# A change to a kernel

A Trainium2 kernel in raw Bass. Each change is traced through the code before it is run; then its result is given, and at the end why.

## The inputs

From the reference program:

~~~python
D_MODEL = 1024
BATCH = 1
SEQ = 512
DEPTH = 2
CTX_LEN = 256
GRID_W = 64
HEAD_DIM = 64
D_MIX = D_MODEL
GROUP_W = D_MIX // 4
Q_BLOCK = 128
ROPE_THETA = 10000.0
NORM_EPS = 1e-6
D_FF = 2816
MLA_HEADS = 4
MLA_Q_RANK = 256
MLA_KV_RANK = 128
MLA_NOPE = 64
MLA_ROPE = 32
MLA_V = 64
RWKV_HEADS = 4
RWKV_N = 64
RWKV_W_LORA = 32
RWKV_A_LORA = 32
RWKV_G_LORA = 64
RWKV_LNX_EPS = 64e-5
NA_HEADS = 4
NA_WIN_R = 8
NA_WIN_C = 16
GQA_Q_HEADS = 4
GQA_KV_HEADS = 2
MLA_COLS = MLA_Q_RANK + MLA_KV_RANK + MLA_ROPE
RWKV_COLS = 3 * GROUP_W + 2 * RWKV_W_LORA + 2 * RWKV_A_LORA + RWKV_G_LORA
NA_COLS = 3 * GROUP_W
GQA_COLS = (GQA_Q_HEADS + 2 * GQA_KV_HEADS) * HEAD_DIM
N_IN_COLS = MLA_COLS + RWKV_COLS + NA_COLS + GQA_COLS
MIX_SPLITS = [MLA_COLS, MLA_COLS + RWKV_COLS, MLA_COLS + RWKV_COLS + NA_COLS]
kernel_name = 'hybrid_parallel_group_diffusion_trunk'
~~~

The reference program's inputs, by name, type and shape:

~~~text
x: float32 [1, 512, 1024]
c: float32 [1, 1024]
ctx: float32 [1, 256, 1024]
c_ctx: float32 [1024]
w_mod: float32 [2, 1024, 9216]
b_mod: float32 [2, 9216]
norm_ffn1: float32 [2, 1024]
ffn1_w_gu: float32 [2, 1024, 5632]
ffn1_w_down: float32 [2, 2816, 1024]
norm_mix: float32 [2, 1024]
w_in: float32 [2, 1024, 2656]
w_out: float32 [2, 1024, 1024]
mla_q_norm: float32 [2, 256]
mla_kv_norm: float32 [2, 128]
mla_w_uq: float32 [2, 256, 384]
mla_w_ukv: float32 [2, 128, 512]
mla_qn: float32 [2, 96]
mla_kn: float32 [2, 96]
rwkv_shift: float32 [2, 2, 960]
rwkv_w0: float32 [2, 2, 256]
rwkv_w2: float32 [2, 2, 32, 256]
rwkv_a0: float32 [2, 2, 256]
rwkv_a2: float32 [2, 2, 32, 256]
rwkv_g2: float32 [2, 64, 256]
rwkv_k_k: float32 [2, 256]
rwkv_k_a: float32 [2, 256]
rwkv_r_k: float32 [2, 4, 64]
rwkv_lnx_g: float32 [2, 256]
rwkv_lnx_b: float32 [2, 256]
na_qn: float32 [2, 64]
na_kn: float32 [2, 64]
na_rpb: float32 [2, 4, 15, 31]
gqa_qn: float32 [2, 64]
gqa_kn: float32 [2, 64]
norm_ffn2: float32 [2, 1024]
ffn2_w_gu: float32 [2, 1024, 5632]
ffn2_w_down: float32 [2, 2816, 1024]
~~~

## The kernel

This version passes the check below. Parts that the changes do not touch are left out, as marked.

~~~python
from contextlib import ExitStack
import numpy as np
import concourse.bass as bass
from concourse import mybir
F32 = mybir.dt.float32
F32R = mybir.dt.float32r
ACT = mybir.ActivationFunctionType
ALU = mybir.AluOpType
AXX = mybir.AxisListType.X
P = 128
D_MODEL, SEQ, CTX, DEPTH, D_FF = 1024, 512, 256, 2, 2816
GRID_W, GRID_R, HEAD = 64, 8, 64
# ... lines 13 to 26 left out
G_DECAY = float(np.exp(-0.5))
MASKED = -1e30
U_QC, U_KV, U_KR, U_RW, U_WA, U_GD, U_NQ, U_NK, U_GQ, U_GK = 0, 2, 3, 4, 10, 11, 12, 14, 18, 20
# ... lines 30 to 40 left out
CONSTS = ["ident", "ones", "ones64", "center64", "rot_g", "rot_m", "ident2", "sel_sums", "spread_a", "spread_b", "spread_c"]
class Signal:
    def __init__(self, sem, first=0):
        self.sem, self.base = sem, first
    def at(self, n):
        return self.base + n
    def phase_end(self, n):
        self.base += n
def build_trunk(nc, A):
    with ExitStack() as ctx:
        start = (nc.sbuf_base + 63) // 64 * 64
        R_H = start
        R_N = R_H + KD * NT * 4
# ... lines 54 to 61 left out
        def at(name, shape, off, dt=F32):
            return nc.alloc_sbuf_tensor_at(name, shape, dt, offset=off)
# ... lines 64 to 69 left out
        TOK = NT * 4
# ... lines 71 to 73 left out
        mix = at("mix", [P, KD, NT], R_N)
# ... lines 75 to 86 left out
        K_ = {n: const[:, i, :] for i, n in enumerate(CONSTS)}
# ... lines 88 to 91 left out
        small = tmp("small", [P, 16])
# ... lines 93 to 98 left out
        gate, glu = out_sb
# ... lines 100 to 108 left out
        ps = ctx.enter_context(nc.psum_tensor("ps", [P, 8, 512], F32))
# ... lines 110 to 120 left out
        def sem(name, first=0):
# ... lines 122 to 148 left out
        EPS, LN_Q64, LN_Q96, EPS_KK, EPS_LNX, FOLD, LN_HALF, HALF_COL, HEAD_INV, HEAD_EPS, HEAD_LNC = 0, 1, 2, 3, 4, 5, 7, 8, 9, 10, 11
        STRIPES = 4
        SMALL = [1e-6, float(np.log(HEAD ** -0.5)), float(np.log(MLA_D ** -0.5)), 1e-12, 64e-5]
        def col(name, j=0, rows=slice(0, P)):
            a = COLS[name][0] + j
            return cols_all[rows, layer[0], a:a + 1]
# ... lines 155 to 278 left out
                    act.dma_start(small[:, :], A["small"]).then_inc(setup_loaded.sem, 16)
# ... lines 280 to 349 left out
        def gained_hi(act, tile, nt, mid=False):
            for span, w in tokens_of(nt):
                mm = act.activation(hn_hi[:, bass.ds(tile, 1), moved(span, mid)].rearrange("p a t -> p (a t)"),
                                    h[:, bass.ds(tile, 1), span].rearrange("p a t -> p (a t)"), ACT.Identity,
                                    scale=moda[:, w, bass.ds(tile, 1)])
# ... lines 355 to 365 left out
        def rstd_act(act, nt, half, mid=False):
            act.wait_ge(ms_ready.sem, ms_ready.at(1))
            act.activation(lnv[:, 0:nt].rearrange("p (a t) -> p a t", a=2), sum_view(nt), ACT.Ln,
                           bias=small[:, EPS:EPS + 1], scale=1.0 / D_MODEL).then_inc(ln_done.sem, 1)
            act.wait_ge(ln_done.sem, ln_done.at(1))
            for span in ([slice(0, nt)] if not mid else [LAT, CTXT]):
                mm = act.activation(rstd[:, moved(span, mid)], lnv[:, span], ACT.Exp, scale=-0.5,
                                    bias=small[:, LN_HALF:LN_HALF + 1] if half else 0.0)
# ... lines 374 to 423 left out
        def ffn(l, which, nt, following, mod_plan=None, more=True, fresh=False, nxt=None):
# ... lines 425 to 430 left out
            with nc.Block() as block:
# ... lines 432 to 460 left out
                def _(act):
# ... lines 462 to 470 left out
                    def gate_up(i, half, last):
# ... lines 472 to 477 left out
                        for span, w in tokens_of(nt):
                            mm = act.activation(gate[:, span], gate[:, span], ACT.Identity,
                                                bias=gate[:, nt + w:nt + w + 1])
# ... lines 481 to 655 left out
        def ffn_seven(l, which, following, mod_plan, fresh, nxt):
# ... lines 657 to 790 left out
            with nc.Block() as block:
# ... lines 792 to 1010 left out
                def _(dve):
# ... lines 1012 to 1015 left out
                    def gate_lo_made(n):
                        dve.wait_ge(slot_hi_ready.sem, slot_hi_ready.at(hi_at["gate", n]))
# ... lines 1018 to 1165 left out
                    def scaled(n, s):
                        dve.wait_ge(*product_at(n, ("gate", "up")[s]))
                        dve.tensor_tensor((gate, glu)[s][:, 0:NTX], plain_ps(n, s), rstd[:, 0:NTX], ALU.mult).then_inc(combined.sem, 1)
# ... lines 1169 to 1358 left out
        def in_proj(l, mj0, nt):
# ... lines 1360 to 1365 left out
            wide = [i for i in range(pairs) if i not in narrow]
# ... lines 1367 to 1372 left out
            with nc.Block() as block:
# ... lines 1374 to 1414 left out
                def _(dve):
# ... lines 1416 to 1419 left out
                    def scale(i, s):
# ... lines 1421 to 1457 left out
        def out_proj(l, nt, following, nxt, spread):
            pairs = KD // 2
            COND_BANKS = (4, 6)
            with nc.Block() as block:
# ... lines 1462 to 1471 left out
                def _(act):
                    split_hi(act, 0, KD, 0)
                    for k in range(KD):
                        act.activation(g_hi[:, k, 0:nt], mix[:, k, 0:nt], ACT.Copy).then_inc(mix_hi_ready.sem, 1)
# ... lines 1476 to 1531 left out
        bias = tmp("bias", [P, 4, 3, 256])
# ... lines 1533 to 1568 left out
        def qkv(l, nt):
# ... lines 1570 to 1572 left out
            slots = [psf[:, 1024 * i:1024 * i + NT] for i in range(3)]
# ... lines 1574 to 1580 left out
            Q = slice(0, nt)
# ... lines 1582 to 1608 left out
            with nc.Block() as block:
                @block.sync
                def _(sp):
                    sp.dma_start(rope[:, :, :], A["rope"]).then_inc(mix_loaded.sem, 16)
                    sp.dma_start(bias[:, :, :, :], A["bias"][l]).then_inc(mix_loaded.sem, 16)
# ... lines 1614 to 1616 left out
                def _(act):
                    def square(x, t):
# ... lines 1619 to 1622 left out
                        act.activation(hsq[b % N_HSQ][:, 0:t.shape[-1]], t, ACT.Square).then_inc(hsq_ready.sem, 1)
                    def q_nope(j, use, n):
# ... lines 1625 to 1630 left out
                        act.activation(q_mla[2 * j + 1][0:MLA_NOPE, Q], x[half(1), Q], ACT.Copy).then_inc(slot_freed[use % 3].sem, 1)
                    def k_nope(j, use, n):
# ... lines 1633 to 1635 left out
                        act.activation(kn_raw[j][:, :], x, ACT.Copy).then_inc(slot_freed[use % 3].sem, 1)
                    def rstds(rows, last, n):
                        t = Q if rows == QUERIES else slice(0, NT)
                        act.wait_ge(hsq_summed.sem, sums_until(last))
                        act.activation(head_ln[rows, t], sq_sums[rows, t], ACT.Ln, bias=small[rows, HEAD_EPS:HEAD_EPS + 1],
                                       scale=small[rows, HEAD_INV:HEAD_INV + 1]).then_inc(head_ln_done.sem, 1)
                        act.wait_ge(head_ln_done.sem, head_ln_done.at(n))
                        act.activation(rstd_rows[rows, t], head_ln[rows, t], ACT.Exp, scale=-0.5,
                                       bias=small[rows, HEAD_LNC:HEAD_LNC + 1]).then_inc(head_rstd_ready.sem, 1)
# ... lines 1645 to 1652 left out
                    act.activation(head_ln[:, :], slots[U_KV_SUM % 3], ACT.Ln, bias=small[:, EPS:EPS + 1],
                                   scale=1.0 / P).then_inc(slot_freed[U_KV_SUM % 3].sem, 1)
                    act.wait_ge(*freed(U_KV_SUM))
                    act.activation(kv_rstd[:, :], head_ln[:, :], ACT.Exp, scale=-0.5).then_inc(head_rstd_ready.sem, 1)
# ... lines 1657 to 1660 left out
                    act.activation(q_rope[:, Q], slots[U_QR % 3][:, Q], ACT.Copy, scale=col("mqr")).then_inc(slot_freed[U_QR % 3].sem, 1)
# ... lines 1662 to 1680 left out
                    for n, b in enumerate(TURNED_BY_ACT):
                        act.wait_ge(v_turned.sem, v_turned.at(b + 1))
                        dst, src = turned_out(b)
                        act.activation(dst, src, ACT.Copy).then_inc(slot_freed[U_TURN[b] % 3].sem, 1)
# ... lines 1685 to 1799 left out
                def _(dve):
                    def gained(x, t, g):
                        t = t[:, Q] if x in IN_QUERIES else t
                        dve.wait_ge(hsq_ready.sem, hsq_ready.at(sq_at[x] + 1))
                        dve.tensor_scalar(t, t, g, None, ALU.mult).then_inc(rope_gained.sem, 1)
# ... lines 1805 to 1823 left out
                    def values_out(use, n, t0):
                        dve.wait_ge(proj_ready.sem, proj_ready.at(n))
                        dve.tensor_copy(v_mla[:, t0:t0 + 3, :].rearrange("p a b -> p (a b)"),
                                        slots[use % 3]).then_inc(slot_freed[use % 3].sem, 1)
# ... lines 1828 to 1836 left out
                    dve.tensor_tensor(gain_pair[:, 1:2], col("mqn"), col("mkn"), ALU.mult).then_inc(gains_ready.sem, 1)
# ... lines 1838 to 1865 left out
                    dve.tensor_copy(head_rstd[:, 0:nt // P, :].rearrange("p t c -> p (t c)"),
                                    slots[U_STATS % 3][:, 0:nt // P * N_STAT]).then_inc(slot_freed[U_STATS % 3].sem, 1)
# ... lines 1868 to 1889 left out
        def attention(l, nt):
# ... lines 1891 to 1941 left out
            with nc.Block() as block:
                @block.tensor
                def _(pe):
# ... lines 1945 to 1966 left out
                    def weigh(n):
# ... lines 1968 to 1978 left out
                        pe.transpose(ps[:, 6 + n % 2, P:2 * P], sums_wide[:, n % 2, :], K_["ident"]).then_inc(pv_ready.sem, 1)
# ... lines 1980 to 2001 left out
                def _(act):
                    def exps(n, i):
# ... lines 2004 to 2006 left out
                        if scaled_by_act(n):
                            act.activation(stats[:, b:b + 1], stats[:, 12 + b:13 + b], ACT.Copy,
                                           scale=head_rstd[:, qt, stat:stat + 1]).then_inc(max_scaled.sem, 1)
# ... lines 2010 to 2014 left out
                        act.activation(probs[:, b, 0:nk], ps_s(n, i), ACT.Exp, bias=stats[:, b:b + 1],
                                       scale=head_rstd[:, qt, stat:stat + 1],
                                       accum_out=stats[:, 4 + b:5 + b]).then_inc(exp_ready[i].sem, 1)
                    def copy_first(n, i):
# ... lines 2019 to 2021 left out
                        copy_turned(n, i, 0, lambda o, x: act.activation(o, x, ACT.Copy)).then_inc(probs_t_ready[0].sem, 1)
                    def copy_sums(n):
# ... lines 2024 to 2026 left out
                        act.activation(sums_inv[:, n % 2, :], ps[:, 6 + n % 2, P:2 * P], ACT.Copy).then_inc(sums_spread.sem, 1)
                    for n in range(N + 2):
# ... lines 2029 to 2041 left out
                        if n == 0:
                            act.wait_ge(v_turned.sem, v_turned.at(1))
                            act.activation(v_na[:, 0:8, P:2 * P], late_out(8, 8), ACT.Copy).then_inc(v_na_copied.sem, 1)
# ... lines 2045 to 2047 left out
                def _(pool):
                    pool.wait_ge(keep_ready.sem, keep_ready.at(2))
                    own = 0
                    for n in range(SHIFTED):
# ... lines 2052 to 2054 left out
                        wide = lambda c: c.broadcast_to([P, width])
# ... lines 2056 to 2059 left out
                        pool.tensor_tensor(t, t, wide(keep[:, n:n + 1]), ALU.mult).then_inc(shift_step.sem, 1)
# ... lines 2061 to 2069 left out
                def _(dve):
# ... lines 2071 to 2101 left out
                    def invert_sums(n):
# ... lines 2103 to 2107 left out
                        dve.reciprocal(sums_wide[:, n % 2, :].rearrange("p (a b) -> p a b", b=HEAD),
                                       stats[:, 4 + b:6 + b].rearrange("p (a b) -> p a b", b=1).broadcast_to(
                                           [P, 2, HEAD])).then_inc(sum_inverted.sem, 1)
# ... lines 2111 to 2153 left out
        lora = tmp("lora", [P, 512])
# ... lines 2155 to 2175 left out
        y_sum = [at(f"y_sum{i}", [P, NT], R_N + (2 + i) * TOK) for i in range(2)]
# ... lines 2177 to 2185 left out
        features, features_end, rest_ready = sem("features"), sem("features_to_end"), sem("rest_ready")
# ... lines 2187 to 2190 left out
        x_ready, xt_ready, t_ready = ([sem(f"{n}{g}") for g in range(3)] for n in ("x_ready", "xt_ready", "t_ready"))
# ... lines 2192 to 2195 left out
        chunk_ready, reff_ready, yloc_added, trans_ready = (
# ... lines 2197 to 2200 left out
        fin_ps, fin_v, fin_a = sem("final_products"), sem("final_vector"), sem("final_scalar")
        def rwkv(l, nt, following):
            ROUNDS = [(hp, d) for hp in range(2) for d in range(2)]
            K_OF, R_OF, V_OF = U_RW + 2, U_RW, U_RW + 4
            slots = [psf[:, i * 1024:i * 1024 + NT] for i in range(4)]
            GROUPS, LEVELS = 3, 6
            UG = UNITS // GROUPS
            STEPS, BLOCKS = GROUPS * (LEVELS - 1), GROUPS * LEVELS
            PER_GROUP = LEVELS - 1
# ... lines 2210 to 2221 left out
            out_spans = spans if nt == NT else ((0, SEQ),)
            Q = slice(0, nt)
# ... lines 2224 to 2234 left out
            def feature_products(eng, link, r):
# ... lines 2236 to 2263 left out
                eng.tensor_tensor(bk_end[:, 0, :], bk_end[:, 0, :], f[2][:, :], ALU.mult).then_inc(features_end.sem, 1)
            def first_features(dve, link):
# ... lines 2266 to 2280 left out
                dve.tensor_tensor(kk_n[:, 0, :], kk_n[:, 0, :], y_sum[0][:, :], ALU.mult).then_inc(kk_raw.sem, 1)
# ... lines 2282 to 2292 left out
                dve.tensor_tensor(kk_n[:, 1, :], kk_n[:, 1, :], y_sum[1][:, :], ALU.mult).then_inc(kk_raw.sem, 1)
            def add_diagonal(pool, r, g):
                eye = K_["ident2"][:, 0:CH].rearrange("p (a b) -> p a b", a=1).broadcast_to([P, UG, CH])
                pool.wait_ge(wkv_masked.sem, wkv_masked.at(r * NTT + 2 * g + 2))
                pool.tensor_tensor(sc[:, of_group(g), 0, :], sc[:, of_group(g), 0, :], eye, ALU.add).then_inc(diag_ready.sem, 1)
            def place_decay(pool, r):
                i2 = K_["ident2"][:, 0:CH].rearrange("p (a b) -> p a b", a=1).broadcast_to([P, NCH, CH])
# ... lines 2300 to 2304 left out
            def first_ends(pool, link):
# ... lines 2306 to 2309 left out
                link(pool.tensor_copy(kd_sum[0][:, :], f[1][:, :]))
# ... lines 2311 to 2313 left out
                link(pool.tensor_tensor(bk_end[:, 1, :], bk_end[:, 0, :], f[1][:, :], ALU.mult))
                pool.tensor_tensor(bk_end[:, 0, :], bk_end[:, 0, :], f[2][:, :], ALU.mult).then_inc(features_end.sem, 1)
# ... lines 2316 to 2324 left out
            with nc.Block() as block:
                @block.sync
                def _(sp):
                    sp.dma_start(lora[:, :], A["lora"][l]).then_inc(lora_loaded.sem, 16)
# ... lines 2329 to 2333 left out
                def _(act):
                    own = [0]
                    def link(ins):
                        own[0] += 1
                        ins.then_inc(a_step.sem, 1)
                        act.wait_ge(a_step.sem, a_step.at(own[0]))
                    act.activation(u[0:64, U_WA, :], u[0:64, U_WA, :], ACT.Tanh).then_inc(tanh_done.sem, 1)
                    act.activation(u[0:64, U_GD, Q], u[0:64, U_GD, Q], ACT.Tanh, scale=0.5).then_inc(tanh_done.sem, 1)
                    half = small[:, HALF_COL:HALF_COL + 1]
                    def gate_tanhs(r, i):
                        hp, d = ROUNDS[r]
                        act.wait_ge(lora_ready.sem, lora_ready.at(2 * r + i + 1))
                        if r >= 1:
                            act.wait_ge(features_end.sem, features_end.at(r))
                        c = 4 * i + 2 * d + hp
                        act.activation(f[i][:, :], slots[0] if r >= 1 else slots[i], ACT.Tanh, scale=0.5,
                                       bias=half_bias[:, c:c + 1]).then_inc(gate_tanh.sem, 1)
                    def gate_decay(r):
                        act.wait_ge(gate_tanh.sem, gate_tanh.at(2 * r + 1))
                        act.activation(f[2][:, :], f[0][:, :], ACT.Identity, scale=0.5, bias=half).then_inc(gate_parts.sem, 1)
                    def gate_rate(r):
                        act.wait_ge(gate_tanh.sem, gate_tanh.at(2 * r + 2))
                        act.wait_ge(gate_parts.sem, gate_parts.at(3 * r + 1))
                        act.activation(f[0][:, :], f[1][:, :], ACT.Identity, scale=0.5, bias=half).then_inc(gate_parts.sem, 1)
                    def gate_key(r):
                        hp = ROUNDS[r][0]
                        act.wait_ge(gate_parts.sem, gate_parts.at(3 * r + 2))
                        act.activation(f[1][:, :], f[1][:, :], ACT.Identity, scale=half_ka[:, hp:hp + 1],
                                       bias=ka_mid[:, hp:hp + 1]).then_inc(gate_parts.sem, 1)
                    def key_norm(hp):
                        act.wait_ge(sums_ready.sem, sums_ready.at(hp + 1))
                        link(act.activation(y_sum[hp][:, :], slots[2 + hp], ACT.Ln, bias=small[:, EPS_KK:EPS_KK + 1]))
                        act.activation(y_sum[hp][:, :], y_sum[hp][:, :], ACT.Exp, scale=-0.5).then_inc(rsq_ready.sem, 1)
                    def spans_of(r):
                        return (f[4], f[3], f[5]) if ROUNDS[r][1] == 0 else (f[5], f[6], f[4])
                    def decay_through(r):
                        act.wait_ge(exps_in.sem, exps_in.at(r + 1))
                        act.activation(ar[:, 1 + r % 2, :], spans_of(r)[1][:, :], ACT.Exp,
                                       scale=-G_DECAY).then_inc(exps_out.sem, 1)
                    def growth(r):
                        act.activation(bk[:, 0, :], spans_of(r)[1][:, :], ACT.Exp, scale=G_DECAY).then_inc(exps_out.sem, 1)
                    def decay_before(r):
                        if r >= 1:
                            act.wait_ge(*turn_done(r - 1, 1))
                        act.activation(ar[:, 0, :], spans_of(r)[0][:, :], ACT.Exp, scale=-G_DECAY).then_inc(exps_out.sem, 1)
                    def decays_on(r):
                        if r >= 1:
                            act.wait_ge(*turn_done(r - 1, 3))
                        act.activation(bk_end[:, 0, :], spans_of(r)[2][:, :], ACT.Exp, scale=-G_DECAY).then_inc(exps_out.sem, 1)
                        act.activation(chunk_decay[:, r % 2, :], f[3][:, CH - 1::CH], ACT.Exp,
                                       scale=-G_DECAY).then_inc(exps_out.sem, 1)
                    def copy_values(hp):
                        act.wait_ge(nat_turned.sem, nat_turned.at(hp + 1))
                        act.activation(v_rw[hp][:, :, :].rearrange("p a b -> p (a b)"), slots[0], ACT.Copy).then_inc(nat_copied.sem, 1)
                    def copy_natural(r):
                        act.wait_ge(*turn_done(r, 1))
                        act.activation(a_mv[:, :, 0:64], slots[0].rearrange("p (a b) -> p a b", b=64),
                                       ACT.Copy).then_inc(nat_copied.sem, 1)
                    def transpose_out(r, li, g):
                        act.wait_ge(step_ready.sem, step_ready.at(r * STEPS + GROUPS * (li - 1) + g + 1))
                        done = xt_ready[g] if li < LEVELS - 1 else inverted
                        act.activation(xt_inv[:, of_group(g), :], in_bank(BANK_XT[g]), ACT.Copy).then_inc(done.sem, 1)
                    def w_out(r, g):
# ... lines 2397 to 2402 stand in the diff
                    act.preload_act_table_set("natural_log_exp_and_others")
                    key_norm(0)
                    decay_through(0)
                    growth(0)
                    decay_before(0)
                    copy_values(0)
                    key_norm(1)
                    copy_values(1)
                    act.wait_ge(rest_ready.sem, rest_ready.at(1))
                    decays_on(0)
                    for r, (hp, d) in enumerate(ROUNDS):
                        more = r + 1 < len(ROUNDS)
# ... lines 2415 to 2424 stand in the diff
                            gate_rate(r + 1)
                        transpose_out(r, 3, 0)
                        if more:
                            gate_key(r + 1)
# ... lines 2429 to 2441 left out
                            decay_before(r + 1)
                        w_out(r, 2)
                        if more:
                            decays_on(r + 1)
# ... lines 2446 to 2460 stand in the diff
                        hp, d = ROUNDS[r]
                        q = slice(64 * i + 32 * d, 64 * i + 32 * d + 32)
                        for a, e in spans:
                            mm = pe.matmul(out[:, a:e], lora[q, hp * P:(hp + 1) * P], u[q, U_WA, a:e],
                                           start=True, stop=True)
                        mm.then_inc(lora_ready.sem, 1)
                    def turn_tile(src):
                        for tt in range(NTT):
                            t = slice(tt * P, (tt + 1) * P)
                            mm = pe.transpose(slots[0][:, t], src[:, t], K_["ident"])
# ... lines 2471 to 2473 left out
                    def score_tile(r, tt):
                        if tt == 0:
                            pe.wait_ge(features.sem, features.at(r + 1))
                        if r >= 1 and tt == 0:
                            pe.wait_ge(reff_ready.sem, reff_ready.at(r))
# ... lines 2479 to 2486 left out
                    def first_step(r, g):
# ... lines 2488 to 2490 left out
                        for i, n in enumerate(units(g)):
                            for b in range(2):
                                pe.matmul(in_bank(BANK_X[g])[hr(b), i, :], sc[hr(b), n, 0, :], K_["ident"][hr(b), hr(b)],
                                          start=True, stop=True)
                        for b in range(2):
                            mm = pe.matmul(ps[hr(1 - b), BANK_XT[g], 0:UG * CH], K_["ident"][hr(b), hr(b)],
                                           sc[hr(b), of_group(g), 0, :], start=True, stop=True)
                        mm.then_inc(lx_ready.sem, 1)
                    def block_product(r, k, g):
                        pe.wait_ge(diag_ready.sem, diag_ready.at(GROUPS * r + g + 1))
                        pe.wait_ge(x_ready[g].sem, k + x_ready[g].at(r * PER_GROUP + 1))
# ... lines 2502 to 2506 left out
                    def step_products(r, k, g, last=False):
                        pe.wait_ge(*(mv_copied.sem, mv_copied.at(GROUPS * r + g + 1)) if last else
                                   (x_ready[g].sem, x_ready[g].at(r * PER_GROUP + 1)))
                        pe.wait_ge(t_ready[g].sem, k + t_ready[g].at(r * PER_GROUP + 1))
                        if not last:
                            pe.wait_ge(xt_ready[g].sem, k + xt_ready[g].at(r * PER_GROUP + 1))
# ... lines 2513 to 2520 left out
                    def values_product(r, g):
                        pe.wait_ge(xt_ready[g].sem, xt_ready[g].at((r + 1) * PER_GROUP))
                        for i, n in enumerate(units(g)):
                            for b in range(2):
# ... lines 2525 to 2530 stand in the diff
                        low_rank(0, i, slots[i])
                    for hp in range(2):
                        pe.wait_ge(kk_squared.sem, kk_squared.at(hp + 1))
                        for a, e in spans:
                            mm = pe.matmul(slots[2 + hp][:, a:e], K_["ones64"], y_sum[hp][:, a:e], start=True, stop=True)
                        mm.then_inc(sums_ready.sem, 1)
                    pe.wait_ge(gate_tanh.sem, gate_tanh.at(2))
                    turn_tile(u[:, V_OF, :])
                    pe.wait_ge(*values_done(0))
                    turn_tile(u[:, V_OF + 1, :])
# ... lines 2541 to 2545 left out
                    for r, (hp, d) in enumerate(ROUNDS):
                        more = r + 1 < len(ROUNDS)
                        first_step(r, 2)
                        block_product(r, 0, 0)
                        block_product(r, 0, 1)
                        if r >= 1:
                            pe.wait_ge(round_done.sem, round_done.at(r))
                        else:
# ... lines 2554 to 2565 stand in the diff
                                block_product(r, k, g)
                            for g in range(GROUPS):
# ... lines 2568 to 2573 stand in the diff
                            values_product(r, g)
                        for g in range(GROUPS):
                            step_products(r, LEVELS - 2, g, True)
                        pe.wait_ge(*nat_done(r))
                        pe.wait_ge(features_end.sem, features_end.at(r + 1))
# ... lines 2579 to 2619 left out
                        def outputs(i):
                            c = slice(order[i] * CH, (order[i] + 1) * CH)
                            for j in range(2):
                                mm = pe.matmul(slots[0][hr(j), c], states[hr(j), i, :], r_eff[hr(j), c], start=True, stop=True)
# ... lines 2624 to 2631 left out
                        for i in range(1, NCH):
# ... lines 2633 to 2639 left out
                            if i == 4:
                                pe.wait_ge(yloc_added.sem, yloc_added.at(r + 1))
                                pe.wait_ge(reff_ready.sem, reff_ready.at(r + 1))
                            for n in OUTPUTS_AT.get(i, ()):
                                if n in with_output:
                                    outputs(n)
                            if i + 1 < NCH - 1:
                                addends(i + 1)
                            if more and i in SCORES_AT:
# ... lines 2649 to 2672 stand in the diff
                    def link(ins):
                        own[0] += 1
                        ins.then_inc(v_step.sem, 1)
                        dve.wait_ge(v_step.sem, v_step.at(own[0]))
# ... lines 2677 to 2681 left out
                    for hp in range(2):
                        dve.tensor_scalar(kk_n[:, hp, :], u[:, K_OF + hp, :], col("kk", hp), None,
                                          ALU.mult).then_inc(kk_raw.sem, 1)
                    dve.wait_ge(tanh_done.sem, tanh_done.at(2))
                    dve.tensor_scalar(u[0:64, U_GD, Q], u[0:64, U_GD, Q], 0.5, 0.5, ALU.mult,
                                      ALU.add).then_inc(tanh_done.sem, 1)
                    dve.wait_ge(scan_loaded.sem, scan_loaded.at(16))
                    first_features(dve, link)
                    dve.wait_ge(mix_loaded.sem, mix_loaded.at(16))
                    def mask_scores(r):
                        d = ROUNDS[r][1]
# ... lines 2693 to 2699 left out
                    def add_outputs(r):
                        hp = ROUNDS[r][0]
                        dve.wait_ge(y_ready.sem, y_ready.at(r + 1))
                        dve.wait_ge(yloc_added.sem, yloc_added.at(r + 1))
                        dve.tensor_tensor(y_sum[hp][:, Q], slots[0][:, Q], y_sum[hp][:, Q], ALU.add).then_inc(round_done.sem, 1)
                    def level_mask(r, k):
                        return masks[:, ROUNDS[r][1], 4 + k:5 + k, :].broadcast_to([P, UG, CH])
                    def first_inverse(r, g):
                        dve.wait_ge(lx_ready.sem, lx_ready.at(r * BLOCKS + g + 1))
                        dve.tensor_tensor(x_inv[:, of_group(g), :], level_mask(r, 0), in_bank(BANK_X[g]),
                                          ALU.mult).then_inc(x_ready[g].sem, 1)
                    def first_transpose(r, g):
                        dve.tensor_tensor(xt_inv[:, of_group(g), :], level_mask(r, 1), in_bank(BANK_XT[g]),
                                          ALU.mult).then_inc(xt_ready[g].sem, 1)
                    def inverse_out(r, li, g):
                        dve.wait_ge(step_ready.sem, step_ready.at(r * STEPS + GROUPS * (li - 1) + g + 1))
                        dve.tensor_copy(x_inv[:, of_group(g), :], in_bank(BANK_X[g])).then_inc(x_ready[g].sem, 1)
                    def less_product(r, li, g):
                        dve.wait_ge(lx_ready.sem, lx_ready.at(r * BLOCKS + GROUPS * li + g + 1))
                        dve.tensor_tensor(lx[:, of_group(g), :], level_mask(r, li + 1), in_bank(BANK_X[g]),
                                          ALU.mult).then_inc(t_ready[g].sem, 1)
# ... lines 2721 to 2724 left out
                    def end_out(r, i, dst):
                        dve.wait_ge(*turn_done(r, i))
                        dve.tensor_copy(dst[:, :, :].rearrange("p a b -> p (a b)"), slots[0]).then_inc(end_copied.sem, 1)
# ... lines 2728 to 2731 left out
                    for r, (hp, d) in enumerate(ROUNDS):
                        if r >= 1:
                            add_outputs(r - 1)
# ... lines 2735 to 2741 left out
                        if r + 1 < len(ROUNDS):
# ... lines 2743 to 2757 left out
                        if r == len(ROUNDS) - 1:
                            dve.wait_ge(exps_out.sem, exps_out.at(5 * r + 5))
                            dve.wait_ge(features_end.sem, features_end.at(r + 1))
                            for k in range(2):
                                dve.scalar_tensor_tensor(out=f[4 + k][:, Q], in0=u[:, R_OF + k, Q], scalar=col("rk", k),
                                                         in1=kd_sum[k][:, Q], op0=ALU.mult, op1=ALU.mult).then_inc(fin_v.sem, 1)
# ... lines 2764 to 2769 left out
                        dve.tensor_tensor(chunked(r_eff[:, Q]), by_chunk(6, OUT_TT), chunked(ar[:, 1 + r % 2, Q]),
                                          ALU.add).then_inc(reff_ready.sem, 1)
                        if d == 0:
                            dve.tensor_copy(chunked(y_sum[hp][:, Q]), by_chunk(0, OUT_TT)).then_inc(yloc_added.sem, 1)
                        else:
                            dve.tensor_tensor(chunked(y_sum[hp][:, Q]), by_chunk(0, OUT_TT), chunked(y_sum[hp][:, Q]),
                                              ALU.add).then_inc(yloc_added.sem, 1)
                        if r + 1 < len(ROUNDS):
                            mask_scores(r + 1)
# ... lines 2779 to 2804 stand in the diff
                    own = [0]
                    def link(ins):
                        own[0] += 1
                        ins.then_inc(p_step.sem, 1)
                        pool.wait_ge(p_step.sem, p_step.at(own[0]))
                    for hp in range(2):
                        pool.wait_ge(kk_raw.sem, kk_raw.at(hp + 1))
                        pool.tensor_tensor(y_sum[hp][:, :], kk_n[:, hp, :], kk_n[:, hp, :], ALU.mult).then_inc(kk_squared.sem, 1)
                    pool.wait_ge(mix_loaded.sem, mix_loaded.at(16))
                    first_ends(pool, link)
                    for r in range(1, len(ROUNDS)):
                        feature_products(pool, link, r)
# ... lines 2817 to 2821 left out
            for x, n in ((lora_loaded, 16), (scan_loaded, 16), (mix_loaded, 16), (a_step, LINKS_A), (v_step, own_v[0]), (p_step, own_p[0]),
                         (tanh_done, 3), (rest_ready, 1), (halves_ready, 3), (kk_squared, 2), (kk_raw, 4), (rsq_ready, 2), (sums_ready, 2), (lora_ready, 8), (gate_tanh, 8),
                         (gate_parts, 12), (decay_summed, 4), (exps_in, 4), (exps_out, 20), (features, 4), (features_end, 4),
                         (nat_turned, 14), (nat_copied, 6), (end_copied, 8),
                         (wkv_scores, 4 * NTT), (wkv_masked, 4 * NTT), (diag_ready, 4 * GROUPS), (decay_placed, 4), (lx_ready, 4 * BLOCKS),
                         (step_ready, 4 * STEPS), (inverted, 4 * GROUPS),
# ... lines 2828 to 2834 stand in the diff
            with nc.Block() as block:
                @block.sync
                def _(sp):
                    sp.dma_start(A["yT"], h[:, :, LAT]).then_inc(stored.sem, 16)
                    sp.wait_ge(stored.sem, 16)
# ... lines 2840 to 2876 left out
def layout(x, c, ctx, c_ctx, w_mod, b_mod, norm_ffn1, ffn1_w_gu, ffn1_w_down, norm_mix, w_in, w_out,
# ... lines 2878 to 2901 left out
    gq = w_in[:, :, g0:g0 + 256].reshape(L, D_MODEL, 4, HEAD)[:, :, [0, 2, 1, 3]].reshape(L, D_MODEL, 256)
# ... lines 2903 to 2905 left out
    go = w_out[:, 768:].reshape(L, 4, HEAD, D_MODEL)[:, [0, 2, 1, 3]].reshape(L, 256, D_MODEL)
# ... lines 2907 to 2910 left out
    parts = {"n1": norm_ffn1, "nm": norm_mix, "n2": norm_ffn2, "bmod": b_mod, "mq": mla_q_norm, "mkv": mla_kv_norm,
             "mu0": sh[:, 0], "mu1": sh[:, 1], "w0": rwkv_w0.reshape(L, -1), "a0": rwkv_a0.reshape(L, -1),
             "kk": rwkv_k_k, "ka": rwkv_k_a, "rk": rwkv_r_k.reshape(L, -1), "lg": rwkv_lnx_g, "lb": rwkv_lnx_b,
# ... lines 2914 to 2923 left out
    A["lora"] = np.ascontiguousarray(np.concatenate([
# ... lines 2925 to 2927 left out
    col, row = np.arange(P) // GRID_R, np.arange(P) % GRID_R
    kcol, krow = np.arange(256) // GRID_R, np.arange(256) % GRID_R
    for v, (g, w) in enumerate(((0, 0), (1, 8), (3, 32))):
        for p in range(P):
            q = 16 * g + col[p]
# ... lines 2933 to 2938 left out
def constants():
# ... lines 2940 to 2944 left out
        at = offset
# ... lines 2946 to 2970 left out
    small = np.zeros((P, 16), f)
    small[:, 0:5] = np.array([1e-6, np.log(HEAD ** -0.5), np.log(MLA_D ** -0.5), 1e-12, 64e-5])
    small[[0, 32, 64, 96], 5] = 1
    small[[1, 33, 65, 97], 6] = 1
# ... lines 2975 to 3002 left out
        before = (i[:, None] < i[None, :]) if d == 0 else (i[:, None] > i[None, :])
# ... lines 3004 to 3025 left out
~~~

## The check

Each version is built for the chip and then run in the instruction-level simulator with its race detector on. The run must end, and the outputs must be finite and agree with the reference within bounds. A version can fail by a data race, a semaphore race, a deadlock, NaN or inf, wrong values, a read of memory that it has not written, or a refusal by the build. The simulator fills memory that was never written with NaN and refuses most reads of bytes that still belong to an earlier tile.

## Change 1, to the kernel above

~~~diff
--- before.py
+++ after.py
@@ -2397,6 +2397,14 @@
                         act.wait_ge(w_ready.sem, w_ready.at(GROUPS * r + g + 1))
                         act.activation(neg_w[:, of_group(g), :], ps[:, 2 + g, :].rearrange("p (a b) -> p a b", b=P),
                                        ACT.Copy, scale=-1.0).then_inc(w_copied.sem, 1)
+                    def squared(hp, x, wides):
+                        act.wait_ge(fin_ps.sem, fin_ps.at(wides))
+                        act.activation(f[2 + hp][:, Q], x[:, Q], ACT.Square).then_inc(fin_a.sem, 1)
+                    def inverse_root(hp, x, wides):
+                        act.wait_ge(fin_ps.sem, fin_ps.at(wides))
+                        link(act.activation(f[2 + hp][:, Q], x[:, Q], ACT.Ln, bias=small[:, EPS_LNX:EPS_LNX + 1],
+                                            scale=1.0 / HEAD))
+                        act.activation(f[2 + hp][:, Q], f[2 + hp][:, Q], ACT.Exp, scale=-0.5).then_inc(fin_a.sem, 1)
                     act.wait_ge(halves_ready.sem, halves_ready.at(3))
                     for i in range(2):
                         gate_tanhs(0, i)
@@ -2415,10 +2423,17 @@
                         if more:
                             gate_tanhs(r + 1, 0)
                             gate_decay(r + 1)
+                        else:
+                            act.preload_act_table_set("natural_log_exp_and_others")
+                            act.wait_ge(features_end.sem, features_end.at(4))
+                            squared(0, slots[0], 1)
+                            act.activation(f[0][:, Q], slots[0][:, Q], ACT.Copy, scale=col("lg", 0)).then_inc(fin_a.sem, 1)
                         for g in range(GROUPS):
                             transpose_out(r, 1, g)
                         if more:
                             gate_tanhs(r + 1, 1)
+                        else:
+                            inverse_root(0, slots[0], 2)
                         for g in range(GROUPS):
                             transpose_out(r, 2, g)
                         if more:
@@ -2446,15 +2461,8 @@
                         for i in range(NCH - 1):
                             act.wait_ge(state_mm.sem, state_mm.at(r * (NCH - 1) + i + 1))
                             act.activation(states[:, i + 1, :], state_bank(i), ACT.Copy).then_inc(state_ready.sem, 1)
-                    act.preload_act_table_set("natural_log_exp_and_others")
-                    for hp in range(2):
-                        act.wait_ge(fin_ps.sem, fin_ps.at(3 + hp))
-                        act.activation(f[2 + hp][:, Q], slots[1 - hp][:, Q], ACT.Square).then_inc(fin_a.sem, 1)
-                    for hp in range(2):
-                        act.wait_ge(fin_ps.sem, fin_ps.at(5 + 2 * hp))
-                        link(act.activation(f[2 + hp][:, Q], slots[1 - hp][:, Q], ACT.Ln, bias=small[:, EPS_LNX:EPS_LNX + 1],
-                                            scale=1.0 / HEAD))
-                        act.activation(f[2 + hp][:, Q], f[2 + hp][:, Q], ACT.Exp, scale=-0.5).then_inc(fin_a.sem, 1)
+                    squared(1, slots[2], 4)
+                    inverse_root(1, slots[2], 6)
                 @block.tensor
                 def _(pe):
                     def low_rank(r, i, out):
@@ -2525,6 +2533,10 @@
                                 mm = pe.matmul(ps[hr(b), BANK_XT[g], (UG + i) * CH:(UG + i + 1) * CH], sc[hr(b), n, 2, :],
                                                v_rw[ROUNDS[r][0]][hr(b), n // 2, hr(n % 2)], start=True, stop=True)
                         mm.then_inc(mv_ready.sem, 1)
+                    def wide(out, w, x):
+                        for a, e in out_spans:
+                            mm = pe.matmul(out[:, a:e], w, x[:, a:e], start=True, stop=True)
+                        mm.then_inc(fin_ps.sem, 1)
                     pe.wait_ge(tanh_done.sem, tanh_done.at(1))
                     pe.wait_ge(lora_loaded.sem, lora_loaded.at(16))
                     for i in range(2):
@@ -2554,12 +2566,17 @@
                             pe.wait_ge(*values_done(1))
                         if more:
                             low_rank(r + 1, 0, slots[0])
+                        else:
+                            wide(slots[0], K_["center64"], y_sum[0])
                         block_product(r, 0, 2)
                         for g in range(GROUPS):
                             step_products(r, 0, g)
                         if more:
                             pe.wait_ge(gate_tanh.sem, gate_tanh.at(2 * (r + 1) + 1))
                             low_rank(r + 1, 1, slots[0])
+                        else:
+                            pe.wait_ge(fin_a.sem, fin_a.at(2))
+                            wide(slots[0], K_["ones64"], f[2])
                         with pe.Fori(1, LEVELS - 2) as k:
                             pe.to_reg(k + x_ready[0].at(r * PER_GROUP + 1))
                             for g in range(GROUPS):
@@ -2568,6 +2585,8 @@
                                 step_products(r, k, g)
                         if more:
                             pe.wait_ge(gate_tanh.sem, gate_tanh.at(2 * (r + 1) + 2))
+                        else:
+                            pe.wait_ge(fin_a.sem, fin_a.at(3))
                         turn(1)
                         for g in range(GROUPS):
                             block_product(r, LEVELS - 2, g)
@@ -2649,24 +2668,20 @@
                                 score_tile(r + 1, SCORES_AT[i])
                             if more and i in FIRST_AT:
                                 first_step(r + 1, FIRST_AT[i])
-                    def wide(out, w, x):
-                        for a, e in out_spans:
-                            mm = pe.matmul(out[:, a:e], w, x[:, a:e], start=True, stop=True)
-                        mm.then_inc(fin_ps.sem, 1)
-                    pe.wait_ge(reff_ready.sem, reff_ready.at(4))
+                    def gate(hp, out):
+                        wide(out, lora[0:64, 256 + hp * P:256 + (hp + 1) * P], u[0:64, U_GD, :])
                     pe.wait_ge(tanh_done.sem, tanh_done.at(3))
-                    for hp in range(2):
-                        pe.wait_ge(fin_v.sem, fin_v.at(hp + 1))
-                        wide(slots[2 + hp], K_["ones64"], f[4 + hp])
-                    wide(slots[1], K_["center64"], y_sum[0])
+                    pe.wait_ge(fin_v.sem, fin_v.at(2))
+                    wide(slots[3], K_["ones64"], f[4])
                     pe.wait_ge(round_done.sem, round_done.at(4))
-                    wide(slots[0], K_["center64"], y_sum[1])
-                    for hp in range(2):
-                        pe.wait_ge(fin_a.sem, fin_a.at(hp + 1))
-                        pe.wait_ge(fin_v.sem, fin_v.at(5 + hp))
-                        wide(slots[1 - hp], K_["ones64"], f[2 + hp])
-                        pe.wait_ge(fin_v.sem, fin_v.at(3 + hp))
-                        wide(slots[2 + hp], lora[0:64, 256 + hp * P:256 + (hp + 1) * P], u[0:64, U_GD, :])
+                    wide(slots[2], K_["center64"], y_sum[1])
+                    wide(slots[1], K_["ones64"], f[5])
+                    pe.wait_ge(fin_a.sem, fin_a.at(4))
+                    pe.wait_ge(fin_v.sem, fin_v.at(4))
+                    wide(slots[2], K_["ones64"], f[3])
+                    gate(0, slots[0])
+                    pe.wait_ge(fin_v.sem, fin_v.at(3))
+                    gate(1, slots[3])
                 @block.vector
                 def _(dve):
                     own = [0]
@@ -2779,26 +2794,30 @@
                             for g in range(2):
                                 first_inverse(r + 1, g)
                                 first_transpose(r + 1, g)
-                    add_outputs(len(ROUNDS) - 1)
-                    def gained(hp):
-                        dve.wait_ge(fin_a.sem, fin_a.at(1 + hp))
-                        dve.tensor_scalar(f[hp][:, Q], slots[1 - hp][:, Q], col("lg", hp), None, ALU.mult).then_inc(fin_v.sem, 1)
-                    def bonus(hp):
-                        dve.wait_ge(fin_ps.sem, fin_ps.at(1 + hp))
-                        dve.tensor_tensor(f[4 + hp][:, Q], slots[2 + hp][:, Q], u[:, V_OF + hp, Q], ALU.mult).then_inc(fin_v.sem, 1)
-                    for hp in range(2):
-                        bonus(hp)
-                    for hp in range(2):
-                        gained(hp)
-                    for hp in range(2):
-                        dve.wait_ge(fin_v.sem, fin_v.at(5 + hp))
-                        dve.wait_ge(fin_a.sem, fin_a.at(3 + hp))
+                    def normalised(hp, rooted):
+                        dve.wait_ge(fin_a.sem, fin_a.at(rooted))
                         link(dve.tensor_tensor(f[hp][:, Q], f[hp][:, Q], f[2 + hp][:, Q], ALU.mult))
-                        dve.wait_ge(fin_v.sem, fin_v.at(3 + hp))
+                    def bonus(hp, x, wides):
+                        dve.wait_ge(fin_ps.sem, fin_ps.at(wides))
+                        dve.tensor_tensor(f[4 + hp][:, Q], x[:, Q], u[:, V_OF + hp, Q], ALU.mult).then_inc(fin_v.sem, 1)
+                    def with_bonus(hp, added):
+                        dve.wait_ge(fin_v.sem, fin_v.at(added))
                         link(dve.scalar_tensor_tensor(out=f[hp][:, Q], in0=f[hp][:, Q], scalar=col("lb", hp),
                                                       in1=f[4 + hp][:, Q], op0=ALU.add, op1=ALU.add))
-                        dve.wait_ge(fin_ps.sem, fin_ps.at(6 + 2 * hp))
-                        dve.tensor_tensor(mix[:, 2 + hp, Q], f[hp][:, Q], slots[2 + hp][:, Q], ALU.mult).then_inc(fin_v.sem, 1)
+                    def gated(hp, x, wides):
+                        dve.wait_ge(fin_ps.sem, fin_ps.at(wides))
+                        dve.tensor_tensor(mix[:, 2 + hp, Q], f[hp][:, Q], x[:, Q], ALU.mult).then_inc(fin_v.sem, 1)
+                    normalised(0, 3)
+                    add_outputs(len(ROUNDS) - 1)
+                    bonus(0, slots[3], 3)
+                    dve.wait_ge(fin_ps.sem, fin_ps.at(4))
+                    dve.tensor_scalar(f[1][:, Q], slots[2][:, Q], col("lg", 1), None, ALU.mult).then_inc(fin_v.sem, 1)
+                    with_bonus(0, 3)
+                    bonus(1, slots[1], 5)
+                    gated(0, slots[0], 7)
+                    normalised(1, 5)
+                    with_bonus(1, 5)
+                    gated(1, slots[3], 8)
                     own_v[0] = own[0]
                 @block.gpsimd
                 def _(pool):
@@ -2828,7 +2847,7 @@
                          (mv_ready, 4 * GROUPS), (mv_copied, 4 * GROUPS), (w_ready, 4 * GROUPS), (w_copied, 4 * GROUPS),
                          (chunk_ready, 8), (reff_ready, 4), (yloc_added, 4), (trans_ready, 4),
                          (state_ready, 4 * NCH), (state_mm, 4 * (NCH - 1)), (addends_ready, 4 * (NCH - 2)), (y_ready, 4), (round_done, 4),
-                         (fin_ps, 8), (fin_v, 8), (fin_a, 4), *((x, 4 * PER_GROUP) for x in x_ready + xt_ready + t_ready)):
+                         (fin_ps, 8), (fin_v, 7), (fin_a, 5), *((x, 4 * PER_GROUP) for x in x_ready + xt_ready + t_ready)):
                 x.phase_end(n)
         own_v, own_p = [0], [0]
         def store():
~~~

### Trace

1. The diff, hunk by hunk.
 - ACT helpers `squared` and `inverse_root`: write `f[2+hp]`, read a slot, use `fin_ps`, `fin_a`, `a_step`.
 - ACT round loop: in round 3 only, a preload, a wait on `features_end.at(4)`, `squared(0, slots[0], 1)`, a scaled Copy into `f[0]`, then `inverse_root(0, slots[0], 2)`.
 - ACT tail: the two old loops become `squared(1, slots[2], 4)` and `inverse_root(1, slots[2], 6)`.
 - PE: `wide` moves up. Round 3 gains two `wide` calls on `slots[0]` and waits on `fin_a` 2 and 3.
 - PE tail: new order over slots 3, 2, 1, 2, 0, 3. The wait on `reff_ready.at(4)` goes.
 - DVE tail: new helpers and order; `f[1]` is made from `slots[2]`.
 - Phase ends: `fin_v` 7, `fin_a` 5, `fin_ps` 8.

2. Counts. `fin_ps`: centre 0 =1, ones on `f[2]` =2, ones on `f[4]` =3, centre 1 =4, ones on `f[5]` =5, ones on `f[3]` =6, gates =7 and 8. `fin_a`: square 0 =1, Copy =2, root 0 =3, square 1 =4, root 1 =5. `fin_v`: two `scalar_tensor_tensor` =2, `bonus(0)` =3, `f[1]` =4, `bonus(1)` =5, `gated(0)` =6, `gated(1)` =7. All match the new constants. ACT links stay four: two in `key_norm`, two in `inverse_root`. DVE links are counted by `own_v[0] = own[0]`.

3. Is `y_sum[0]` final when round 3 reads it? ROUNDS is (0,0), (0,1), (1,0), (1,1). The sum for `hp` 0 ends with `add_outputs(1)`, the second `round_done`. PE waits `round_done.at(3)` before `wide(slots[0], K_["center64"], y_sum[0])`. That wait also covers the DVE read of `slots[0]` in `add_outputs(2)`. Closed.

4. Does ACT overwrite `f[0]` or `f[2]` too soon? In rounds 0 to 2 `gate_tanhs(r + 1, 0)` waits `features_end.at(r + 1)` and writes `f[0]`, and `gate_decay` writes `f[2]`. In round 3 `features_end.at(4)` stands in the same place. The last Pool reader shown, `bk_end[:, 0, :] * f[2]`, carries that increment. Closed for the printed readers; the middle of `feature_products` is left out.

5. Chain on `slots[0]` in round 3. PE centre (1); ACT Square and Copy, both on ACT (1, 2); PE waits `fin_a.at(2)` and writes ones (2); ACT waits 2, reads with Ln, links, runs Exp (3); PE waits `fin_a.at(3)` before `turn(1)`. The Ln overwrites `f[2]` only after PE has read it. Closed.

6. Can that chain deadlock? ACT needs `features_end.at(4)` before `transpose_out(3, 1, g)`. Pool's inputs for round 3, `exps_out` and the gate parts, are made in ACT's round 2. PE issues centre 0 and the first `step_products` without any `fin_a`. Its wait at 2 depends on those ACT operations, which precede `transpose_out`. `inverse_root(0)` needs `fin_ps` 2, issued before the Fori. No cycle in the printed lines.

7. The removed `reff_ready.at(4)`. Inside PE's state loop, `if i == 4:` waits `yloc_added.at(r + 1)` and `reff_ready.at(r + 1)`, so round 3 already waits for 4 of each. NCH is 12 with 64-token chunks over 768, so i = 4 occurs. The tail writes follow. Redundant wait, closed.

8. PE tail, slot by slot. With `psf[:, i * 1024:i * 1024 + NT]`, slot 0 is banks 0 and 1, slot 1 banks 2 and 3, slot 2 banks 4 and 5, slot 3 banks 6 and 7. `wide(slots[3], ..., f[4])` waits `fin_v.at(2)`. Centre 1 waits `round_done.at(4)`, given after `normalised(0, 3)`, which needs only `fin_a` 3. The second write of slot 2 waits `fin_a.at(4)` and `fin_v.at(4)`, so both readers are done. Slot 0 is free after `round_done.at(4)`. Slot 3 is rewritten after `fin_v.at(3)`, the increment of `bonus(0)`. No write meets a reader.

9. DVE values. `f[4]` is overwritten after `fin_ps` 3 and `f[5]` after 5, when PE has read them. `normalised(1, 5)` reads `f[1]` with no `fin_v` wait of its own. The Trainium skill says a same-engine read after write needs a semaphore. `fin_a` 5 follows `fin_ps` 6, and PE issued that product only after `fin_v.at(4)`; the chain orders it. `gated(0)` writes `mix[:, 2]`, the bytes of `y_sum[0]`, after `fin_ps` 7; `gated(1)` writes the bytes of `y_sum[1]` after 8. Closed.

10. Operands. Copy with a per-partition `scale=col("lg", 0)` has the form of `scale=col("mqr")`. Square, Ln, Exp and Copy follow the preload, and round 3 has no Tanh. Each old product by `lg` or by the root is kept, so the arithmetic is unchanged.

11. Who reads slot 2 after centre 1? ACT: `act.wait_ge(fin_ps.sem, fin_ps.at(4))`, then Square of `slots[2][:, Q]`. DVE: `dve.wait_ge(fin_ps.sem, fin_ps.at(4))`, then `dve.tensor_scalar(f[1][:, Q], slots[2][:, Q], ...)`. Is there anything between these two? The removed `gained` waited `fin_a.at(1 + hp)`, the completion of ACT's Square on that slot. The new line waits only for the PE product. DVE's preceding `bonus(0)` depends on `fin_ps` 3 and says nothing of ACT. ACT takes no `fin_v` wait.

12. Both engines are released by the fourth `fin_ps` and stream the same banks, all four quadrants: banks 4 and 5 with 768 columns each, bank 4 alone with 512. "The Trainium skill", page "PSUM — Partial Sum Buffer", states that two engines on one bank and quadrant at once raise a collision, reads against reads included, and colliding readers get wrong data. The half for `hp` 0 avoids this because its Square and Copy are both on ACT. If DVE is still in `bonus(0)`, it may come late, but that PSUM multiply starts after `fin_ps` 3 and no wait orders its end against ACT's Square.

13. Weighing. Counts, dependencies, slot reuse and the round 3 insertion all close. One fault remains: the unordered ACT and DVE reads of banks 4 and 5 after `fin_ps.at(4)`. Missing order is certain; actual overlap depends on timing, and the bytes themselves are only read, so a detector that compares only writes with reads would stay silent. The forecast is a PSUM bank conflict. If read pairs are not reported, the version should pass; its riskiest access would then be `normalised(1, 5)`, closed by `pe.wait_ge(fin_v.sem, fin_v.at(4))`.

Verdict before the run: it fails with a data race (chance of passing: 45 in 100).

### Result

The version failed with a data race.

~~~text
PsumBankConflict: PSUM bank conflict (core 0): Activation READ(ps) and the earlier DVE READ(ps) both use PSUM bank 4, partitions 0-31, and nothing orders them: the earlier instruction is DVE instruction #1375 and engine Activation is only synchronized with DVE instructions through #1373.
Prior Instruction I-14656 : DVE TensorScalarPtr wait:S[final_products]>=4 out=[dt.float32@f1_188_set:[[768, 128], [1, 768]]] in=[dt.float32@ps_set+2048:[[4096, 128], [1, 768]], dt.float32@cols_66_set+130:[[282, 128], [1, 1]]] op0=AluOpType.mult reverse0=False op1=AluOpType.bypass reverse1=False apply_transpose=False is_tensor_scalar_addr=False is_scalar_tensor_tensor=False is_tensor_tensor_scan=False negate_second_output=False  update:S[final_vector]++1
Current Instruction I-11661 : ACT Activation wait:S[final_products]>=4 out=[dt.float32@f3_190_set:[[768, 128], [1, 768]]] in=[dt.float32@ps_set+2048:[[4096, 128], [1, 768]], 0, 1, 0] func=ActivationFunctionType.Square  update:S[final_scalar]++1
~~~

## Trying a fix

Steps 11 and 12 found this fault. I-14656 is DVE's `tensor_scalar` into `f[1]`, I-11661 is ACT's Square into `f[3]`; both wait only for `final_products` 4 and start at element 2048 of `ps`, bank 4. DVE must wait for `fin_a` 4 instead.

~~~diff
--- before.py
+++ after.py
@@ -2811,5 +2811,5 @@
                     add_outputs(len(ROUNDS) - 1)
                     bonus(0, slots[3], 3)
-                    dve.wait_ge(fin_ps.sem, fin_ps.at(4))
+                    dve.wait_ge(fin_a.sem, fin_a.at(4))
                     dve.tensor_scalar(f[1][:, Q], slots[2][:, Q], col("lg", 1), None, ALU.mult).then_inc(fin_v.sem, 1)
                     with_bonus(0, 3)
~~~

The fourth `fin_a` is the Square's completion, and the Square itself waits for `fin_ps` 4, so DVE reads bank 4 after both. ACT needs no later DVE result to reach that Square, so no cycle forms. No count changes. PE already takes `fin_a` 4 and `fin_v` 4 before rewriting slot 2. The remaining risk is a fault later in the tail that this stop hid; the printed waits on slots 0, 1 and 3 close. Chance of passing: 90 in 100.

The patched version passed the check.

The check found no other fault in the patched version; it was not run on a chip. The patch cures the fault. It gives up only the chance that DVE's multiply and ACT's Square both read slot 2 at once, which is the overlap at fault, and keeps the rest of the change. That slots 0, 1 and 3 close rests partly on left-out lines. The printed lines show no second such pair to mend.

## Why change 1 failed

The rule that decides the case stands in the Trainium skill's PSUM page: two engines on one bank and quadrant need an order, two reads included. Before the change the old `gained` had it through `dve.wait_ge(fin_a.sem, fin_a.at(1 + hp))`, the completion of ACT's Square on the same slot.

A chip would be harmed if the reads overlap: the skill page records an error status and wrong data for colliding readers. Not run on a chip.

The trace in hindsight. The forecast before the run of the change was right. Steps 11 and 12 decided it. The result settles the doubt in step 13: read pairs are reported. Steps 4 and 6 rested partly on left-out lines of `feature_products` and Pool. Step 9's chain for `normalised(1, 5)` holds in the failing version and in the patched version alike, since `pe.wait_ge(fin_v.sem, fin_v.at(4))` still stands before the product behind `fin_a` 5.

To carry over. When ACT and DVE accesses to one PSUM bank and quadrant are moved or re-timed, check that one starts only after the other's completion, by a wait of its own or through a chain of waits, and not merely after the same matmul. This holds even if both only read, and even if they read different columns.
